# A change to a kernel

A Trainium2 kernel in raw Bass. Each change is traced through the code before it is run; then its result is given, and at the end why.

## The inputs

From the reference program:

~~~python
D_MODEL = 1024
BATCH = 1
SEQ = 512
DEPTH = 2
DEC_BATCH = 8
DEC_SEQ = 1
PAST_LEN = 1024
PAGE_SIZE = 128
N_HEADS = 16
HEAD_DIM = D_MODEL // N_HEADS
N_KV_HEADS = 4
GROUP = N_HEADS // N_KV_HEADS
ROPE_FRACTION = 4
ROPE_THETA = 500000.0
N_IDX_HEADS = 8
IDX_DIM = 64
TOPK_MAX = 256
D_FF = 2816
CONV_W = 3
Q_BLOCK = 128
N_MIXERS = 2
N_A_LAYERS = (DEPTH + 1) // 2
N_B_LAYERS = DEPTH // 2
EPS = 1e-6
FORGET_BIAS_MEAN = 4.0
QKV_COLS = (N_HEADS + 2 * N_KV_HEADS) * HEAD_DIM
IN_A_COLS = QKV_COLS + N_IDX_HEADS * IDX_DIM + IDX_DIM + N_IDX_HEADS
IN_B_COLS = QKV_COLS + N_HEADS
A_SPLITS = (N_HEADS * HEAD_DIM, (N_HEADS + N_KV_HEADS) * HEAD_DIM, QKV_COLS,
            QKV_COLS + N_IDX_HEADS * IDX_DIM, QKV_COLS + N_IDX_HEADS * IDX_DIM + IDX_DIM)
B_SPLITS = (N_HEADS * HEAD_DIM, (N_HEADS + N_KV_HEADS) * HEAD_DIM, QKV_COLS)
kernel_name = 'hybrid_dsa_fox_convffn_adaln_step'
~~~

The reference program's inputs, by name, type and shape:

~~~text
x_prompt: float32 [1, 512, 1024]
x_sample: float32 [8, 1, 1024]
cache_k_a: float32 [1, 80, 128, 4, 64]
cache_v_a: float32 [1, 80, 128, 4, 64]
cache_kidx_a: float32 [1, 80, 128, 64]
cache_k_b: float32 [1, 80, 128, 4, 64]
cache_v_b: float32 [1, 80, 128, 4, 64]
cache_logf_b: float32 [1, 80, 128, 16]
state_conv: float32 [2, 8, 2, 2816]
page_table: int32 [8, 8]
c_prompt: float32 [1, 1024]
c_sample: float32 [8, 1024]
w_ada: float32 [2, 1024, 6144]
b_ada: float32 [2, 6144]
g_mix: float32 [2, 1024]
g_ffn: float32 [2, 1024]
w_in_a: float32 [1, 1024, 2120]
w_o_a: float32 [1, 1024, 1024]
w_in_b: float32 [1, 1024, 1552]
b_f: float32 [1, 16]
w_o_b: float32 [1, 1024, 1024]
w_up: float32 [2, 1024, 5632]
conv_w: float32 [2, 3, 2816]
conv_b: float32 [2, 2816]
w_down: float32 [2, 2816, 1024]
g_final: float32 [1024]
~~~

## The kernel

This version passes the check below. Parts that the changes do not touch are left out, as marked.

~~~python
from contextlib import ExitStack
import numpy as np
import concourse.bass as bass
from concourse import mybir
F32 = mybir.dt.float32
F32R = mybir.dt.float32r
I32 = mybir.dt.int32
ALU = mybir.AluOpType
ACT = mybir.ActivationFunctionType
AX = mybir.AxisListType
ds = bass.ds
P = 128
D = 1024
SEQ = 512
NS = 8
TOK = SEQ + NS
HT = TOK // 2
KC = D // P
NH, NKV, HD = 16, 4, 64
# ... lines 20 to 32 left out
QT = SEQ // P
# ... lines 34 to 39 left out
CC = 9
PC = 256
R = 4
HK = 4
K_ID, K_ROT, K_COS, K_SIN = 0, 128, 256, 256 + TOK
# ... lines 45 to 85 left out
GROUPS = [(0, FC - 16), (FC - 16, 8), (FC - 8, 8)]
# ... lines 87 to 120 left out
def used(sec, i, j, h=1):
    return half_no(sec, i, j, h) + 3
# ... lines 123 to 125 left out
STORES = [6, 9, 15, 18, 19]
def build(nc, I, O):
    with ExitStack() as ctx:
        def sb(name, shape, dt=F32):
            return ctx.enter_context(nc.sbuf_tensor(name, shape, dt))[tuple(slice(0, n) for n in shape)]
        sems = {}
        def S(name):
            if name not in sems:
                sems[name] = ctx.enter_context(nc.semaphore(name))
            return sems[name]
        ps = ctx.enter_context(nc.psum_tensor("ps", [P, 8, 512], F32))
        def pair(p, rows=P, lo=0):
            return ps[lo:lo + rows, 2 * p:2 * p + 2, 0:HT]
        const = sb("const", [P, K_N])
        ident = const[:, K_ID:K_ID + P]
        swap = const[:, K_ROT:K_ROT + P]
        diag16 = const[:, K_D16:K_D16 + NS]
        ones = sb("ones", [P, P])
        zeros = sb("zeros", [P, P])
        epsc = sb("epsc", [P, 1])
# ... lines 146 to 149 left out
        xT = sb("xT", [P, KC, TOK])
# ... lines 151 to 154 left out
        hH, hL = shared(("hH", [P, KC, TOK], F32R), ("hL", [P, KC, TOK], F32R))
        kmore = sb("kmore", [P, 2 * KC * TOK])
        wH = sb("wH", [P, 2, HK, PC], F32R)
        wL = sb("wL", [P, 2, HK, PC], F32R)
        cT = sb("cT", [P, KC, 32])
        vT = sb("vT", [P, 40])
        badaT = sb("badaT", [P, DEPTH * NADA])
        cwT = sb("cwT", [P, FC, 40])
        cs0 = sb("cs0", [P, DEPTH, FC, NS])
# ... lines 164 to 170 stand in the diff
        scrap = sb("scrap", [1, 2])
        scrap2 = sb("scrap2", [1, 1])
        A_N = 19900
        arena = sb("arena", [P, A_N])
        at = [0]
        def part(n, reset=None):
            if reset is not None:
                at[0] = reset
            a = arena[:, at[0]:at[0] + n]
            at[0] += n
            assert at[0] <= A_N, at[0]
            return a
        hT = arena[:, A_N - KC * TOK:A_N].rearrange("p (k t) -> p k t", k=KC)
# ... lines 184 to 241 left out
        zg = part(5 * NH)
        gT = part(FC * TOK, 0).rearrange("p (k t) -> p k t", k=FC)
        aS = part(2 * (TOK + 2)).rearrange("p (b t) -> p b t", b=2)
# ... lines 245 to 252 stand in the diff
        def panel_ready(pe, sec, i, j):
            s, _, full = fill(sec, i, j)
            pe.wait_ge(S(full_name(sec, s)), full)
# ... lines 256 to 258 left out
        def slot_free(sp, sec, i, j):
            s, before, _ = fill(sec, i, j)
            sp.wait_ge(S(f"ring_free{s}"), before)
# ... lines 262 to 276 left out
        class Chain:
# ... lines 278 to 280 left out
            def link(self, ins):
                Chain.n += 1
                ins.then_inc(S("dve_step"), 1)
                self.eng.wait_ge(S("dve_step"), Chain.n)
        pool_n = [0]
        def in_turn(pool, ins):
            pool_n[0] += 1
            ins.then_inc(S("pool_step"), 1)
            pool.wait_ge(S("pool_step"), pool_n[0])
        ENG = ("pe", "act", "dve", "pool")
        phase_n = {e: 0 for e in ENG}
        def phase_end(eng, me):
            phase_n[me] += 1
            eng.drain().then_inc(S(f"phase_{me}"), 1)
            for e in ENG:
                if e != me:
                    eng.wait_ge(S(f"phase_{e}"), phase_n[me])
        def settle(dve, n=0):
            dve.memset(scrap[0:1, n:n + 1], 0.0)
        def load_panel(sp, sec, i, j, w, k0, nk, c0, cols=PC):
            s = slot_free(sp, sec, i, j)
            src = w.rearrange("(k p) c -> p k c", p=P)[:, k0:k0 + nk, ds(c0, cols)]
            sp.dma_start(panel_view(s, cols)[:, 0:nk, :], src).then_inc(S(f"ring_full{s}"), 16)
# ... lines 304 to 316 left out
        def _(sp):
            sp.dma_start(cload[0:1, :], I["c_prompt"]).then_inc(S("in_vec"), 16)
            sp.dma_start(cload[1:CC, :], I["c_sample"]).then_inc(S("in_vec"), 16)
            sp.dma_start(vrow[0:DEPTH * NADA, :], I["b_ada"].rearrange("l (m p) -> (l m) p", p=P)).then_inc(S("in_vec"), 16)
            for n, g in enumerate(("g_mix", "g_ffn")):
                sp.dma_start(vrow2[16 * n:16 * n + 16, :], I[g].rearrange("l (m p) -> (l m) p", p=P)).then_inc(S("in_vec"), 16)
            sp.dma_start(vrow2[32:40, :], I["g_final"].rearrange("(m p) -> m p", p=P)).then_inc(S("in_vec"), 16)
            sp.dma_start(const[:, :], I["const"]).then_inc(S("in_const"), 16)
# ... lines 325 to 333 left out
            for l in range(DEPTH):
# ... lines 335 to 347 left out
                with sp.Fori(0, 5) as i:
                    for j in range(4):
                        load_panel(sp, f"up{l}", i, j, I["w_up"][l], 0, KC, (i * 2 + (1 + j // 2)) * PC + (j % 2) * FF)
                        if l == 0 and j % 2 == 1:
                            for x in range(j - 1, j + 1):
                                load_panel(sp, "ada1", i, x, I["w_ada"][1], 0, KC, (i * 4 + (NUP + 2 + x - NADA // 2)) * PC)
# ... lines 354 to 359 stand in the diff
                act.wait_ge(S(full_name(sec, s)), full)
            act.wait_ge(S("w_used"), half_no(sec, i, j, h) + 1)
            act.activation(wH[:, h, 0:nk, 0:cols], panel_view(s)[:, HK * h:HK * h + nk, 0:cols], ACT.Copy).then_inc(S("w_hi"), 1)
        def split_low(eng, sec, i, j, h, nk=HK, cols=PC, sem="w_lo"):
            s, _, _ = fill(sec, i, j)
            eng.wait_ge(S("w_hi"), half_no(sec, i, j, h) + 1)
            eng.tensor_tensor(wL[:, h, 0:nk, 0:cols], panel_view(s)[:, HK * h:HK * h + nk, 0:cols],
                              wH[:, h, 0:nk, 0:cols].bitcast(F32), ALU.subtract).then_inc(S(sem), 1)
        def half_ready(pe, sec, i, j, h):
            s, _, _ = fill(sec, i, j)
# ... lines 370 to 388 stand in the diff
                half_ready(pe, sec, i, j, h)
                mm_half(pe, h, pairs, HK * h, HK, h == 0, h == 1, wait)
        def ada_panel(pe, sec, i, j, bank):
# ... lines 392 to 402 left out
        def ada_row(act, sec, i, j, x, bank):
            s, before, _ = fill(sec, i, j)
            act.wait_ge(S(f"ring_free{s}"), before + 1)
            act.activation(sq[:, x % 2, 0:PC], ps[:, bank, 0:PC], ACT.Copy).then_inc(S("ad_row"), 1)
        def ada_result(act, n, bank):
            act.wait_ge(S("ad_turn"), n + 1)
            for m in range(2):
                mt, c = n * 2 + m, CC * m
                ins = act.activation(ada[:, ds(mt, 1), :].rearrange("p o c -> p (o c)"), ps[:, bank, c:c + CC], ACT.Identity,
                                     bias=badaT[:, ds(mt, 1)])
# ... lines 413 to 430 left out
        def x_done(eng, n, kc):
            if n % 2 == 1:
# ... lines 433 to 446 stand in the diff
                    split_high(act, NEXT[n], 0, 0, kc // 4)
                if kc >= 2:
                    act.wait_ge(S("rms_sum"), n * KC + kc - 1)
                x_done(act, n, kc)
# ... lines 451 to 502 stand in the diff
        def tiles_in(l, pn):
            return sum(1 for tile in TILES[l] if tile[0] == pn)
# ... lines 505 to 518 left out
        def pe_head(pe, l):
            tag, sec = f"hd{l}", f"head{l}"
            T = TILES[l]
            for t in range(len(T) + 2):
# ... lines 523 to 538 left out
                if 0 <= u < len(T) and turned(l, u):
# ... lines 540 to 547 left out
                    pe.transpose(ps[0:NS, 7, 0:rows], src[0:rows, SEQ:TOK], ident[0:rows, 0:rows]).then_inc(S(f"{tag}_tr"), 1)
        def act_head(act, l):
            tag = f"hd{l}"
            T = TILES[l]
            def tok_major(t):
# ... lines 553 to 558 left out
                dst = lf[0:NS, QT, :] if kind == "fg" else new[0:NS, c0:c0 + rows]
                act.activation(dst, ps[0:NS, 7, 0:rows], ACT.Copy).then_inc(S(f"{tag}_tok"), 1)
            sec = f"head{l}"
            for t in range(len(T) + 2):
# ... lines 563 to 569 stand in the diff
                        u = t - 3
                        if upto(rotates, l, u):
# ... lines 572 to 577 left out
                    act.activation(v520(raw[0:rows, t % 3, :]), pair(t % 2, rows), ACT.Copy).then_inc(S(f"{tag}_raw"), 1)
# ... lines 579 to 584 left out
            for src, new, name in ((ktok, knew, "k"), (Vt, vnew, "v")):
                act.dma_start(O[f"{name}_{x}_p"].rearrange("(t p) c -> p t c", p=P), src).then_inc(S("stores"), 16)
                act.dma_start(O[f"{name}_{x}_s"], new[0:NS, :]).then_inc(S("stores"), 16)
            if l == 0:
                act.dma_start(O["kidx_p"].rearrange("(t p) c -> p t c", p=P), ikw[:, :, 0:HD]).then_inc(S("stores"), 16)
                act.dma_start(O["kidx_s"], ikws[0:NS, 0:HD]).then_inc(S("stores"), 16)
        def dve_head(dve, l):
            tag = f"hd{l}"
            T = TILES[l]
            ch = Chain(dve)
# ... lines 595 to 601 stand in the diff
                rows = HD if T[t][3] == "ikw" else P
                dve.wait_ge(S(f"{tag}_raw"), t + 1)
# ... lines 604 to 615 left out
                dve.tensor_tensor(out, sq[0:rows, 0, :], sq[0:rows, 1, :], ALU.add).then_inc(S(f"{tag}_fm"), 1)
# ... lines 617 to 637 left out
        def pe_score(pe):
# ... lines 639 to 649 left out
            def dots(b):
# ... lines 651 to 653 left out
                for e in range(2):
                    lo = HD * e
# ... lines 656 to 658 left out
            for u in range(NPAIR):
# ... lines 660 to 663 left out
                for o in range(2):
                    lo = HD * o
# ... lines 666 to 674 left out
            pe.transpose(ps[0:64, 2, 0:NS], iwx[0:NS, :], ident[0:NS, 0:NS]).then_inc(S("sk_iwt"), 1)
# ... lines 676 to 684 left out
        def act_score(act):
            def keys(b):
                if b == 0:
                    act.wait_ge(S("stores"), 16 * STORES[0])
                act.wait_ge(S("sk_turn"), b + 1)
                act.wait_ge(S("sk_dots"), b + 1)
                act.activation(ikb[:, b % 2, :], ps[:, 4 + b % 2, :], ACT.Copy).then_inc(S("sk_evac"), 1)
# ... lines 692 to 700 left out
            act.activation(iwbd[0:64, :], ps[0:64, 2, 0:NS], ACT.Copy).then_inc(S("sk_iwbd"), 1)
# ... lines 702 to 707 left out
            act.activation(scs[0:NS, 0:PAST].rearrange("p (a c) -> p a c", a=2), ps[0:NS, 0:2, :], ACT.Copy).then_inc(S("sk_scs"), 1)
            act.activation(scs[0:NS, PAST:PAST + 1], ps[0:NS, 2, 16:17], ACT.Copy).then_inc(S("sk_scs"), 1)
# ... lines 710 to 718 left out
        def dve_score(dve):
            ch = Chain(dve)
            dve.tensor_tensor(iwx[0:NS, :].rearrange("p (b h) -> p b h", h=NIH), const[0:NS, K_E8:K_E8 + 64].rearrange("p (b h) -> p b h", h=NIH),
                              ikws[0:NS, HD:72].unsqueeze(1).to_broadcast([NS, NS, NIH]), ALU.mult).then_inc(S("sk_iwx"), 1)
# ... lines 723 to 745 left out
        def act_logf(act):
# ... lines 747 to 750 left out
            act.activation(e, e, ACT.Exp, scale=-1.0).then_inc(S("lf_act"), 1)
            act.wait_ge(S("lf_act"), 2)
            act.activation(e, e, ACT.Ln, bias=ones[:, 0:1]).then_inc(S("lf_act"), 1)
            act.wait_ge(S("lf_done"), 1)
            act.dma_start(O["logf_p"].rearrange("(t p) c -> p t c", p=P), lf[:, 0:QT, :]).then_inc(S("stores"), 16)
# ... lines 756 to 1033 left out
        def pool_attn(pool, l):
# ... lines 1035 to 1037 left out
            for g in range(NKV):
                n, half = g + l * NKV, 64 * (g % 2)
# ... lines 1040 to 1050 left out
            pool.wait_ge(S("w_used"), used(f"q{l}", 3, 0))
            for x in range(4):
                gather_rows(pool, late_keys(x).rearrange("p j c -> p (j c)"), K, 4 + x).then_inc(S(f"late_k{x}"), 16)
        def pe_samp(pe, l):
# ... lines 1055 to 1084 left out
            for n in range(4):
                half, s = n // 2, n % 2
# ... lines 1087 to 1096 left out
            pe.transpose(ps[0:NS, 2, 0:P], pnx, ident).then_inc(S("sp_ptr"), 1)
# ... lines 1098 to 1114 left out
            pe.matmul(ps[:, 7, :], zeros, const[:, 0:512], start=False, stop=True).then_inc(S("sp_ov"), 1)
# ... lines 1116 to 1119 left out
        def keys(eng, copy, l, m):
            eng.wait_ge(S("sp_kbt"), m + 1 + 16 * l)
            eng.wait_ge(S("sp_qkb"), m // 4 + 1 + 4 * l)
            copy(vmore[:, m % 4 * 512:m % 4 * 512 + 512], ps[:, KB_BANKS[m % 6], :]).then_inc(S(f"sp_kb{m % 2}"), 1)
        def act_samp(act, l):
# ... lines 1125 to 1129 left out
            act.activation(ssm[:, 4:5], ssm[:, 0:1], ACT.Exp, bias=ssm[:, 2:3], scale=SCALE).then_inc(S("sp_e"), 1)
            act.wait_ge(S("sp_ptr"), 1 + 2 * l)
            act.activation(PTs[:, 0:4, :].rearrange("p j c -> p (j c)"), ps[:, 0, :], ACT.Copy).then_inc(S("sp_pts"), 1)
            act.wait_ge(S("sp_ptr"), 2 + 2 * l)
            act.activation(pnT[0:NS, :], ps[0:NS, 2, 0:P], ACT.Copy).then_inc(S("sp_pts"), 1)
            for h in range(2):
                act.activation(hH[:, HK * h:HK * h + HK, 0:SEQ], OT[:, HK * h:HK * h + HK, 0:SEQ], ACT.Copy).then_inc(S("o_hi"), 1)
# ... lines 1137 to 1144 left out
        def o_low(dve, l, n, cols):
            k = slice(0, KC) if n == 2 else slice(HK * n, HK * n + HK)
            dve.wait_ge(S("o_hi"), 3 * l + n + 1)
            dve.tensor_tensor(hL[:, k, cols], OT[:, k, cols], hH[:, k, cols].bitcast(F32), ALU.subtract).then_inc(S("o_lo"), 1)
        def dve_samp(dve, l):
# ... lines 1150 to 1158 left out
            dve.tensor_scalar(ssm[:, 2:3], ssm[:, 1:2], -SCALE, None, ALU.mult).then_inc(S("sp_nm"), 1)
            dve.wait_ge(S("sp_e"), 2 + 2 * l)
            dve.tensor_scalar(pnx, diag16, ssm[:, 4:5], None, ALU.mult).then_inc(S("sp_pb"), 1)
# ... lines 1162 to 1188 left out
        def pe_out(pe, l):
            for j in range(4):
                for h in range(2):
                    half_ready(pe, f"o{l}", 0, j, h)
                    if j == 0:
                        pe.wait_ge(S("o_lo"), 3 * l + 3)
                    if j >= 2 and h == 0:
# ... lines 1196 to 1202 stand in the diff
                for h in range(2):
                    split_high(act, f"o{l}", 0, j, h)
        def dve_out(dve, l):
            ch = Chain(dve)
            o_low(dve, l, 2, slice(SEQ, TOK))
            for j in range(5):
                if j < 4:
# ... lines 1210 to 1217 stand in the diff
            tag = f"up{l}"
            def two(sec, i, q, k, wait=None):
                pe.wait_ge(S("up_afree"), k * 2 + (l * FC + 2))
                if l == 0:
                    pe.wait_ge(S("ad_out"), k * 2 + NUP)
                mm_panel(pe, sec, i, 2 * q, (0, 2), wait)
# ... lines 1224 to 1237 left out
                mm_tile(pe, 1, 1, 3, HK, HK, False, True).then_inc(S("w_used"), 1)
# ... lines 1239 to 1251 left out
        def act_up(act, l):
            tag = f"up{l}"
            def out(f, t):
# ... lines 1255 to 1258 left out
                act.activation(v520(aS[:, t, 2:2 + TOK]), pair(2 * t), ACT.Copy).then_inc(S("up_afree"), 1)
                act.wait_ge(S("up_afree"), f + (l * FC + 3))
                cw = cwT[:, fr, :].rearrange("p o c -> p (o c)")
                act.activation(cvA[:, t, 0:SEQ], aS[:, t, 0:SEQ], ACT.Identity, scale=cw[:, 20 * l + 16:20 * l + 17],
                               bias=cw[:, 20 * l + 19:20 * l + 20]).then_inc(S("up_c1"), 1)
            def silu(f, t):
# ... lines 1265 to 1271 stand in the diff
                    out(k * 2 + t, t)
                split_high(act, *nxt, 0)
# ... lines 1274 to 1287 left out
            for q in range(NCV):
                n = min(4, FC - 4 * q)
                act.wait_ge(S("up_cvt"), l * NCV + q + 1)
                act.activation(cvrow[0:10, 4 * q * P:(4 * q + n) * P], ps[0:10, 6 + q % 2, 0:n * P], ACT.Copy).then_inc(S("up_cvo"), 1)
            act.wait_ge(S("up_cvo"), l * NCV + NCV)
            act.dma_start(O["conv_p"][l], cvrow[0:2, :]).then_inc(S("stores"), 16)
            act.dma_start(O["conv_s"][l, :, 1, :], cvrow[2:10, :]).then_inc(S("stores"), 16)
            act.dma_start(O["conv_s"][l, :, 0, :], I["state_conv"][l, :, 1, :]).then_inc(S("stores"), 16)
        def dve_up(dve, l):
            tag = f"up{l}"
            def conv(f, t):
# ... lines 1299 to 1302 left out
                dve.scalar_tensor_tensor(out=cvA[:, t, 0:SEQ], in0=aS[:, t, 1:SEQ + 1], scalar=w1, in1=cvA[:, t, 0:SEQ],
                                         op0=ALU.mult, op1=ALU.add).then_inc(S("up_c2"), 1)
# ... lines 1305 to 1307 left out
                dve.scalar_tensor_tensor(out=cvA[:, t, 0:SEQ], in0=aS[:, t, 2:SEQ + 2], scalar=w2, in1=cvA[:, t, 0:SEQ],
                                         op0=ALU.mult, op1=ALU.add).then_inc(S("up_c3"), 1)
            def gates(done, k):
                dve.wait_ge(S("w_used"), done)
                for t in range(2):
                    f = k * 2 + t
                    dve.wait_ge(S("up_silu"), l * FC + f + 1)
# ... lines 1315 to 1321 stand in the diff
                for t in range(2):
                    conv(k * 2 + t, t)
                lows(*nxt)
                gates(used(sec, i, 2 * q + 1), k)
# ... lines 1326 to 1341 left out
        def pe_down(pe, l):
            tag = f"dn{l}"
            for i in range(2):
                for n in range(len(GROUPS)):
                    for q in range(2):
# ... lines 1347 to 1350 left out
                        for h, nk in halves_of(n):
                            half_ready(pe, tag, i, 2 * n + q, h)
                            if q == 0:
# ... lines 1354 to 1360 stand in the diff
                act.wait_ge(S("up_bfree"), l * FC + 2 + g0 + nk)
            act.activation(hH[:, HK * h:HK * h + nk, :], gT[:, g0:g0 + nk, :], ACT.Copy).then_inc(S("g_hi"), 1)
        def dve_group(dve, l, i, n, h):
            g0, nk = GROUPS[n][0] + HK * h, halves_of(n)[h][1]
# ... lines 1365 to 1367 left out
        def act_down(act, l):
            tag = f"dn{l}"
            for i in range(2):
                for n in range(len(GROUPS)):
                    for q in range(2):
                        for h, nk in halves_of(n):
                            if (i, n, q) > (0, 0, 0):
                                split_high(act, tag, i, 2 * n + q, h, nk)
                            if q == 0 and (i, n, h) > (0, 0, 0):
                                act_group(act, l, i, n, h)
        def dve_down(dve, l):
# ... lines 1379 to 1387 stand in the diff
                    residual(dve, link, l, 5, m, 2 * q + t).then_inc(S(f"{tag}_free"), 1)
                    dve.wait_ge(S(f"{tag}_free"), m + 5)
            for i in range(2):
                for n in range(len(GROUPS)):
                    for q in range(2):
                        for h, nk in halves_of(n):
                            if (i, n, q) > (0, 0, 0):
                                split_low(dve, tag, i, 2 * n + q, h, nk)
                            if q == 0 and (i, n, h) > (0, 0, 0):
                                dve_group(dve, l, i, n, h)
                            if i == 1 and n == q == h == 0:
# ... lines 1399 to 1405 stand in the diff
            pe.wait_ge(S("in_vec"), 96)
            for kc in range(KC):
                pe.transpose(ps[:, 0, kc * CC:kc * CC + CC], cload[0:CC, kc * P:kc * P + P], ident[0:CC, 0:CC])
            pe.transpose(ps[:, 1, 0:96], vrow[0:96, :], ident[0:96, 0:96])
            pe.transpose(ps[:, 1, 96:136], vrow2[0:40, :], ident[0:40, 0:40]).then_inc(S("pr_vec"), 1)
            pe.wait_ge(S("in_x"), 32)
            for kc in range(KC):
# ... lines 1413 to 1417 left out
                pe.transpose(ps[:, b + 1, 0:NS], xsload[0:NS, kc * P:kc * P + P], ident[0:NS, 0:NS]).then_inc(S("pr_x"), 1)
# ... lines 1419 to 1426 left out
            pe.wait_ge(S("rms_rt"), 1)
            pe_ada(pe, "ada0a", 8, 0)
            phase_end(pe, "pe")
            for l in range(DEPTH):
# ... lines 1431 to 1436 stand in the diff
                    pe_score(pe)
                    pe_ada(pe, "ada0b", NSC, 8)
                else:
                    pe_logf(pe)
                phase_end(pe, "pe")
                pe_attn(pe, l)
                phase_end(pe, "pe")
                pe_samp(pe, l)
# ... lines 1445 to 1463 stand in the diff
        def _(act):
            act.dma_start(xload, I["x_prompt"][0].rearrange("(t p) d -> p t d", p=P)).then_inc(S("in_x"), 16)
            act.dma_start(xsload[0:NS, :], I["x_sample"].rearrange("b o d -> (b o) d")).then_inc(S("in_x"), 16)
# ... lines 1467 to 1474 left out
            act.activation(cT[:, :, 0:CC], ps[:, 0, 0:KC * CC].rearrange("p (k c) -> p k c", k=KC), ACT.Silu).then_inc(S("pr_silu"), 1)
            act.activation(badaT[:, :], ps[:, 1, 0:96], ACT.Copy)
            act.activation(vT[:, :], ps[:, 1, 96:136], ACT.Copy)
            for kc in range(KC):
                act.wait_ge(S("pr_x"), kc + 1)
                act.activation(xT[:, kc, 0:SEQ], ps[:, 2 + 2 * (kc % 2), :], ACT.Copy).then_inc(S("pr_xe"), 1)
                act.activation(xT[:, kc, SEQ:TOK], ps[:, 3 + 2 * (kc % 2), 0:NS], ACT.Copy).then_inc(S("pr_xe"), 1)
# ... lines 1482 to 1488 left out
            for h in range(2):
                split_high(act, "head0", 0, 0, h)
# ... lines 1491 to 1497 stand in the diff
                    act_score(act)
                    act_ada(act, "ada0b", NSC, 8)
                else:
                    act_logf(act)
                phase_end(act, "act")
                act_attn(act, l)
                phase_end(act, "act")
                act_samp(act, l)
# ... lines 1506 to 1537 stand in the diff
            ch = Chain(dve)
            dve.memset(epsc[:, :], EPS)
            dve.memset(ones[:, :], 1.0)
            dve.memset(zeros[:, :], 0.0)
# ... lines 1542 to 1559 left out
            for h in range(2):
                split_low(dve, "head0", 0, 0, h)
            phase_end(dve, "dve")
# ... lines 1563 to 1569 stand in the diff
                phase_end(dve, "dve")
                if l == 0:
# ... lines 1572 to 1577 left out
                phase_end(dve, "dve")
                dve_samp(dve, l)
                phase_end(dve, "dve")
# ... lines 1581 to 1600 stand in the diff
                if l == 1:
                    pool.wait_ge(S("rms_ri"), 3)
                in_turn(pool, pool.memset(Qz[:, :, :, :], 0.0))
# ... lines 1604 to 1625 left out
                phase_end(pool, "pool")
                pool_samp(pool, l)
                phase_end(pool, "pool")
                for t in range(2):
# ... lines 1630 to 1636 stand in the diff
    c = np.zeros((P, K_N), f)
    c[:, K_ID:K_ID + P] = np.eye(P, dtype=f)
    half = HD // 4 // 2
# ... lines 1640 to 1677 left out
def kernel(**inputs):
# ... lines 1679 to 1681 left out
    arrays, I, O = {}, {}, {}
    def give(name, a):
        a = np.ascontiguousarray(a)
        arrays[f"in_{name}"] = a
        I[name] = nc.dram_tensor(f"in_{name}", a.shape, mybir.dt.from_np(a.dtype), kind="ExternalInput").ap()
# ... lines 1687 to 1694 left out
    for name, shape, _ in _OUTS:
        O[name] = nc.dram_tensor(f"out_{name}", shape, F32, kind="ExternalOutput").ap()
# ... lines 1697 to 1699 left out
~~~

## The check

Each version is built for the chip and then run in the instruction-level simulator with its race detector on. The run must end, and the outputs must be finite and agree with the reference within bounds. A version can fail by a data race, a semaphore race, a deadlock, NaN or inf, wrong values, a read of memory that it has not written, or a refusal by the build. The simulator fills memory that was never written with NaN and refuses most reads of bytes that still belong to an earlier tile.

## Change 1, to the kernel above

~~~diff
--- before.py
+++ after.py
@@ -164,7 +164,7 @@
         ada = sb("ada", [P, DEPTH * NADA, CC])
         modA = sb("modA", [P, KC, CC])
         sq = sb("sq", [P, 2, TOK])
-        rt = sb("rt", [P, TOK])
+        rs = sb("rs", [P, 8])
         bfb = sb("bfb", [P, NH])
         small = sb("small", [P, 64])
         tmp8 = sb("tmp8", [P, NS])
@@ -245,8 +245,7 @@
         cvA = part(2 * TOK).rearrange("p (b t) -> p b t", b=2)
         acv = part(FC * 10).rearrange("p (k t) -> p k t", k=FC)
         cvrow = part(FF)
-        ytok = part(2 * D, 0).rearrange("p (b d) -> p b d", b=2)
-        ysam = part(D)
+        ytok = part((QT + 1) * D, 0).rearrange("p (b d) -> p b d", b=QT + 1)
         def v520(a):
             return a.rearrange("p (a t) -> p a t", a=2)
         block = ctx.enter_context(nc.Block())
@@ -354,6 +353,15 @@
                 with sp.Fori(0, 2) as i:
                     for j in range(6):
                         load_panel(sp, f"dn{l}", i, j, I["w_down"][l], *GROUPS[j // 2], (i * 2 + j % 2) * PC)
+            for t in range(QT + 1):
+                for half in range(2):
+                    sp.wait_ge(S(f"fi_y{half}"), t + 1)
+                if t < QT:
+                    sp.dma_start(O["y_p"][t * P:t * P + P, :], ytok[:, t, :]).then_inc(S("y_out"), 16)
+                else:
+                    sp.dma_start(O["y_s"], ytok[P - NS:P, t, :]).then_inc(S("y_out"), 16)
+            sp.wait_ge(S("stores"), 16 * STORES[3])
+            sp.wait_ge(S("y_out"), 16 * (QT + 1))
         def split_high(act, sec, i, j, h, nk=HK, cols=PC):
             s, _, full = fill(sec, i, j)
             if h == 0:
@@ -370,19 +378,27 @@
             pe.wait_ge(S("w_lo"), half_no(sec, i, j, h) + 1)
             if h == 1:
                 pe.sem_inc(S(f"ring_free{s}"), 1)
-        def mm_tile(pe, h, t, p, k0, nk, first, last, wait=None):
+        def mm_chunk(pe, h, t, p, k0, kc, first, last):
+            for n, (w, mov) in enumerate(((wH, hH), (wH, hL), (wL, hH))):
+                for half in range(2):
+                    ins = pe.matmul(ps[:, 2 * p + half, 0:HT], w[:, h, kc, t * P:t * P + P],
+                                    mov[:, k0 + kc, half * HT:half * HT + HT], start=(first and n == 0), stop=(last and n == 2))
+            return ins
+        def mm_tile(pe, h, t, p, k0, nk, first, last):
             for kc in range(nk):
-                if wait is not None:
+                ins = mm_chunk(pe, h, t, p, k0, kc, first and kc == 0, last and kc == nk - 1)
+            return ins
+        def mm_half(pe, h, pairs, k0, nk, first, last, wait=None, mid=None):
+            if wait is None:
+                for t, p in enumerate(pairs):
+                    ins = mm_tile(pe, h, t, p, k0, nk, first, last)
+                    if t == 0 and mid is not None:
+                        ins.then_inc(S(mid), 1)
+            else:
+                for kc in range(nk):
                     wait(k0 + kc)
-                for n, (w, mov) in enumerate(((wH, hH), (wH, hL), (wL, hH))):
-                    for half in range(2):
-                        ins = pe.matmul(ps[:, 2 * p + half, 0:HT], w[:, h, kc, t * P:t * P + P],
-                                        mov[:, k0 + kc, half * HT:half * HT + HT],
-                                        start=(first and kc == 0 and n == 0), stop=(last and kc == nk - 1 and n == 2))
-            return ins
-        def mm_half(pe, h, pairs, k0, nk, first, last, wait=None):
-            for t, p in enumerate(pairs):
-                ins = mm_tile(pe, h, t, p, k0, nk, first, last, wait if t == 0 else None)
+                    for t, p in enumerate(pairs):
+                        ins = mm_chunk(pe, h, t, p, k0, kc, first and kc == 0, last and kc == nk - 1)
             ins.then_inc(S("w_used"), 1)
         def mm_panel(pe, sec, i, j, pairs, wait=None):
             for h in range(2):
@@ -433,14 +449,23 @@
                 eng.wait_ge(S(f"o{n // 2}_res"), kc + 1)
             elif n:
                 eng.wait_ge(S(f"dn{n // 2 - 1}_free"), 4 + kc + 1)
+        LANES = (0, P, 2 * P, 3 * P, TOK - P)
         def pe_rms(pe, n, tiles=range(KC)):
             x_done(pe, n, 4)
             for kc in tiles:
+                if kc == 0:
+                    pe.matmul(ps[:, 0, 0:5], zeros, ones[:, 0:5], start=True, stop=False)
                 pe.wait_ge(S("rms_sq"), n * KC + kc + 1)
-                for half in range(2):
-                    ins = pe.matmul(ps[:, half, 0:HT], ones[:, :], sq[:, kc % 2, half * HT:half * HT + HT],
-                                    start=(kc == 0), stop=(kc == KC - 1))
+                for g, t0 in enumerate(LANES):
+                    ins = pe.matmul(ps[:, 0, g:g + 1], sq[:, kc % 2, t0:t0 + P], ones[:, 0:1], start=False, stop=False)
+                if kc == KC - 1:
+                    ins = pe.matmul(ps[:, 0, 0:5], zeros, ones[:, 0:5], start=False, stop=True)
                 ins.then_inc(S("rms_sum"), 1)
+        def pe_spread(pe, n):
+            pe.wait_ge(S("rms_ri"), n + 1)
+            for g in range(QT):
+                pe.matmul(ps[:, 6, g * P:g * P + P], rs[:, g:g + 1].to_broadcast([P, P]), ident, start=True, stop=True)
+            pe.matmul(ps[:, 7, 0:NS], rs[:, QT:QT + 1].to_broadcast([P, P]), ident[:, P - NS:P], start=True, stop=True).then_inc(S("rms_row"), 1)
         def act_rms(act, n):
             for kc in range(KC):
                 if n in NEXT and kc in (2, 6):
@@ -451,52 +476,52 @@
                 act.activation(sq[:, kc % 2, :], xT[:, kc, :], ACT.Square).then_inc(S("rms_sq"), 1)
             act.activation(scrap2[0:1, :], epsc[0:1, :], ACT.Sqrt)
             act.wait_ge(S("rms_sum"), n * KC + KC)
-            act.activation(v520(rt[:, :]), pair(0), ACT.Sqrt, bias=epsc[:, 0:1], scale=1.0 / D).then_inc(S("rms_rt"), 1)
+            act.activation(rs[:, 0:5], ps[:, 0, 0:5], ACT.Sqrt, bias=epsc[:, 0:1], scale=1.0 / D).then_inc(S("rms_rt"), 1)
         def dve_rms(dve, n):
             if n in NEXT:
                 for h in range(2):
                     split_low(dve, NEXT[n], 0, 0, h)
             dve.wait_ge(S("rms_rt"), n + 1)
-            dve.reciprocal(rt[:, :], rt[:, :]).then_inc(S("rms_ri"), 1)
-            dve.wait_ge(S("rms_ri"), n + 1)
-        def normed(eng, n, kc):
-            eng.tensor_tensor(hT[:, kc, :], xT[:, kc, :], rt[:, :], ALU.mult).then_inc(S("rms_t"), 1)
-        def pool_normed(pool, n):
-            pool.wait_ge(S("rms_ri"), n + 1)
+            dve.reciprocal(rs[:, 0:5], rs[:, 0:5]).then_inc(S("rms_ri"), 1)
+        def act_mod(act, n, shift, ahead):
             for kc in range(KC):
-                normed(pool, n, kc)
-        def act_mod(act, n, shift):
-            for kc in range(KC + 1):
-                if kc < KC:
-                    act.wait_ge(S("rms_t"), n * KC + kc + 1)
-                    if kc == 0:
-                        act.wait_ge(S("rms_mod"), n + 1)
-                    act.activation(hT[:, kc, 0:SEQ], hT[:, kc, 0:SEQ], ACT.Identity, bias=shift[:, kc, 0:1], scale=modA[:, kc, 0:1])\
-                        .then_inc(S("rms_v"), 1)
-                if kc >= 1:
-                    act.wait_ge(S("rms_v"), n * KC + kc)
-                    act.wait_ge(S("rms_s"), n * KC + kc)
-                    act.activation(hH[:, kc - 1, :], hT[:, kc - 1, :], ACT.Copy).then_inc(S("rms_hi"), 1)
+                act.wait_ge(S("rms_t"), n * KC + kc + 1)
+                act.activation(hH[:, kc, 0:SEQ], hT[:, kc, 0:SEQ], ACT.Identity, bias=shift[:, kc, 0:1]).then_inc(S("rms_hi"), 1)
+                if kc == 0:
+                    act.wait_ge(S("rms_s"), n + 1)
+                    act.activation(hH[:, :, SEQ:TOK], hT[:, :, SEQ:TOK], ACT.Copy).then_inc(S("rms_his"), 1)
+                if kc == 6:
+                    split_high(act, *ahead, 0)
         def pool_mod(pool, n, shift):
-            pool.wait_ge(S("rms_mod"), n + 1)
-            for kc in range(KC):
-                hs = hT[:, kc, SEQ:TOK]
-                pool.wait_ge(S("rms_t"), n * KC + kc + 1)
-                in_turn(pool, pool.tensor_tensor(hs, hs, modA[:, kc, 1:CC], ALU.mult))
-                pool.tensor_tensor(hs, hs, shift[:, kc, 1:CC], ALU.add).then_inc(S("rms_s"), 1)
+            hs = hT[:, :, SEQ:TOK]
+            pool.wait_ge(S("rms_ts"), n + 1)
+            in_turn(pool, pool.tensor_tensor(hs, hs, modA[:, :, 1:CC], ALU.mult))
+            pool.tensor_tensor(hs, hs, shift[:, :, 1:CC], ALU.add).then_inc(S("rms_s"), 1)
         def dve_gain(dve, n, scale, gain):
             dve.scalar_tensor_tensor(out=modA[:, :, :], in0=scale, scalar=1.0, in1=gain.unsqueeze(2).to_broadcast([P, KC, CC]),
                                      op0=ALU.add, op1=ALU.mult).then_inc(S("rms_mod"), 1)
-        def dve_mod(dve, n):
+        def dve_mod(dve, n, shift, ahead):
+            dve.wait_ge(S("rms_row"), n + 1)
+            dve.wait_ge(S("rms_mod"), n + 1)
+            dve.tensor_tensor(hT[:, :, SEQ:TOK], xT[:, :, SEQ:TOK], ps[:, 7, 0:NS].unsqueeze(1).to_broadcast([P, KC, NS]), ALU.mult)\
+                .then_inc(S("rms_ts"), 1)
             for kc in range(KC + 2):
-                if n and kc < KC:
-                    normed(dve, n, kc)
+                if kc < KC:
+                    dve.scalar_tensor_tensor(out=hT[:, kc, 0:SEQ], in0=xT[:, kc, 0:SEQ], scalar=modA[:, kc, 0:1], in1=ps[:, 6, :],
+                                             op0=ALU.mult, op1=ALU.mult).then_inc(S("rms_t"), 1)
                 if kc >= 2:
-                    dve.wait_ge(S("rms_hi"), n * KC + kc - 1)
-                    dve.tensor_tensor(hL[:, kc - 2, :], hT[:, kc - 2, :], hH[:, kc - 2, :].bitcast(F32), ALU.subtract)\
+                    u = kc - 2
+                    dve.wait_ge(S("rms_hi"), n * KC + u + 1)
+                    dve.scalar_tensor_tensor(out=hL[:, u, 0:SEQ], in0=hT[:, u, 0:SEQ], scalar=shift[:, u, 0:1], in1=hH[:, u, 0:SEQ].bitcast(F32),
+                                             op0=ALU.add, op1=ALU.subtract).then_inc(S("rms_lo"), 1)
+                if kc == 2:
+                    dve.wait_ge(S("rms_his"), n + 1)
+                    dve.tensor_tensor(hL[:, :, SEQ:TOK], hT[:, :, SEQ:TOK], hH[:, :, SEQ:TOK].bitcast(F32), ALU.subtract)\
                         .then_inc(S("rms_lo"), 1)
+                if kc == KC:
+                    split_low(dve, *ahead, 0)
         def split_input(pe, n):
-            return lambda kc: pe.wait_ge(S("rms_lo"), n * KC + kc + 1)
+            return lambda kc: pe.wait_ge(S("rms_lo"), n * (KC + 1) + kc + 2)
         TILES = [[(0, 0, P, "k"), (0, P, P, "k"), (1, 0, P, "v"), (1, P, P, "v"), (2, 0, 72, "ikw"),
                   (3, 0, P, "iq"), (3, P, P, "iq"), (4, 0, P, "iq"), (4, P, P, "iq")],
                  [(0, 0, P, "k"), (0, P, P, "k"), (1, 0, P, "v"), (1, P, P, "v"), (2, 0, NH, "fg")]]
@@ -563,7 +588,7 @@
                 if t < len(T):
                     pn, m0, rows, _ = T[t]
                     ahead = pn + 1 <= T[-1][0]
-                    if m0 == 0 and ahead:
+                    if m0 == 0 and ahead and pn:
                         split_high(act, sec, 0, pn + 1, 0, HK, head_cols(l, pn + 1))
                     act.wait_ge(S("w_used"), used(sec, 0, pn))
                     if t >= 3:
@@ -595,7 +620,7 @@
             for t in range(len(T)):
                 pn = T[t][0]
                 if T[t][1] == 0 and pn + 1 <= T[-1][0]:
-                    for h in range(2):
+                    for h in range(0 if pn else 1, 2):
                         split_low(dve, f"head{l}", 0, pn + 1, h, HK, head_cols(l, pn + 1))
                 if not rotates(l, t):
                     continue
@@ -1196,7 +1221,7 @@
                         pe.wait_ge(S(f"o{l}_res"), 2 * j - 2)
                     if j == 3 and h == 1:
                         pe_rms(pe, 2 * l + 1, range(HK))
-                    mm_half(pe, h, (2 * j % 4, 2 * j % 4 + 1), HK * h, HK, h == 0, h == 1)
+                    mm_half(pe, h, (2 * j % 4, 2 * j % 4 + 1), HK * h, HK, h == 0, h == 1, mid="o_mid" if (j, h) == (3, 1) else None)
         def act_out(act, l):
             act.activation(hH[:, :, SEQ:TOK], OT[:, :, SEQ:TOK], ACT.Copy).then_inc(S("o_hi"), 1)
             for j in range(4):
@@ -1210,8 +1235,11 @@
                     for h in range(2):
                         split_low(dve, f"o{l}", 0, j, h)
                 if j >= 1:
-                    dve.wait_ge(S("w_used"), used(f"o{l}", 0, j - 1))
                     for m in (2 * j - 2, 2 * j - 1):
+                        if m == KC - 2:
+                            dve.wait_ge(S("o_mid"), l + 1)
+                        else:
+                            dve.wait_ge(S("w_used"), used(f"o{l}", 0, j - 1))
                         residual(dve, ch.link, l, 2, m, m % 4).then_inc(S(f"o{l}_res"), 1)
                         dve.wait_ge(S(f"o{l}_res"), m + 1)
         def pe_up(pe, l):
@@ -1265,7 +1293,7 @@
                 act.wait_ge(S("up_c3"), f + (3 + l * FC))
                 act.activation(cvA[:, t, :], cvA[:, t, :], ACT.Silu).then_inc(S("up_silu"), 1)
             def two(sec, i, q, k, nxt):
-                for h in range(2):
+                for h in range(1 if sec == f"{tag}h" else 0, 2):
                     split_high(act, sec, i, 2 * q + 1, h)
                 act.wait_ge(S("w_used"), used(sec, i, 2 * q))
                 for t in range(2):
@@ -1315,7 +1343,7 @@
                     dve.tensor_tensor(v520(gT[:, ds(f, 1), :].rearrange("p o t -> p (o t)")), pair(2 * t + 1), v520(cvA[:, t, :]), ALU.mult)\
                         .then_inc(S("up_bfree"), 1)
             def lows(sec, i, j):
-                for h in range(2):
+                for h in range(1 if (sec, j) == (f"{tag}h", 1) else 0, 2):
                     split_low(dve, sec, i, j, h)
             def two(sec, i, q, k, nxt):
                 lows(sec, i, 2 * q + 1)
@@ -1354,7 +1382,8 @@
                                 pe.wait_ge(S("g_lo"), i * 6 + (12 * l + 2 * n + h + 1))
                             if (i, n, q, h) == (1, 2, 1, 1):
                                 pe_rms(pe, 2 * l + 2, range(HK))
-                            mm_half(pe, h, (2 * q, 2 * q + 1), HK * h, nk, n == 0 and h == 0, n == 2 and h == 1)
+                            mm_half(pe, h, (2 * q, 2 * q + 1), HK * h, nk, n == 0 and h == 0, n == 2 and h == 1,
+                                    mid="dn_mid" if (i, n, q, h) == (1, 2, 1, 1) else None)
         def act_group(act, l, i, n, h):
             g0, nk = GROUPS[n][0] + HK * h, halves_of(n)[h][1]
             if i == 0:
@@ -1379,9 +1408,12 @@
             tag = f"dn{l}"
             dve_group(dve, l, 0, 0, 0)
             def sums(i, q):
-                dve.wait_ge(S("w_used"), used(tag, i, 4 + q))
                 for t in range(2):
                     m = i * 4 + q * 2 + t
+                    if m == KC - 2:
+                        dve.wait_ge(S("dn_mid"), l + 1)
+                    else:
+                        dve.wait_ge(S("w_used"), used(tag, i, 4 + q))
                     def link(ins, m=m):
                         ins.then_inc(S(f"{tag}_dve"), 1)
                         dve.wait_ge(S(f"{tag}_dve"), m + 1)
@@ -1399,7 +1431,15 @@
                                 sums(0, 1)
                 sums(i, 0)
             sums(1, 1)
-        FIN_GROUPS = 2 * QT + 2
+        FIN_GROUPS = 2 * (QT + 1)
+        FIN_BANKS = (1, 2, 3, 4, 5, 6, 7, 1, 2, 3)
+        def final_out(copy, eng, half):
+            eng.wait_ge(S("rms_ri"), 5)
+            for t in range(QT + 1):
+                n = 5 * half + t
+                eng.wait_ge(S("fi_t"), n + 1)
+                lo = 0 if t < QT else 96
+                copy(ytok[lo:P, t, half * 512:half * 512 + 512], ps[lo:P, FIN_BANKS[n], :], rs[lo:P, t:t + 1]).then_inc(S(f"fi_y{half}"), 1)
         @block.tensor
         def _(pe):
             pe.wait_ge(S("in_const"), 16)
@@ -1431,6 +1471,7 @@
                 if l == 1:
                     pe.wait_ge(S("rms_rt"), 3)
                     pe.wait_ge(S("dn0_free"), 4 + KC)
+                pe_spread(pe, 2 * l)
                 pe_head(pe, l)
                 phase_end(pe, "pe")
                 if l == 0:
@@ -1445,19 +1486,21 @@
                 phase_end(pe, "pe")
                 pe_out(pe, l)
                 pe_rms(pe, 2 * l + 1, range(HK, KC))
+                pe_spread(pe, 2 * l + 1)
                 pe_up(pe, l)
                 pe_down(pe, l)
                 pe_rms(pe, 2 * l + 2, range(HK, KC))
-            phase_end(pe, "pe")
             for n in range(FIN_GROUPS):
-                t, half = n // 2, n % 2
-                if n >= 4:
-                    pe.wait_ge(S("fi_y"), n - 3)
+                half, t = n // 5, n % 5
+                bank = FIN_BANKS[n]
                 for k in range(4):
-                    if t < QT:
-                        ins = pe.transpose(ps[:, n % 4, k * P:k * P + P], hT[:, 4 * half + k, t * P:t * P + P], ident)
-                    else:
-                        ins = pe.transpose(ps[0:NS, n % 4, k * P:k * P + P], hT[:, 4 * half + k, SEQ:TOK], ident)
+                    kc = 4 * half + k
+                    pe.wait_ge(S("fi_x"), kc + 1)
+                    if n == 3:
+                        pe.wait_ge(S("dn1_free"), 4 + KC)
+                    if n >= 7:
+                        pe.wait_ge(S("fi_y0"), n - 6)
+                    ins = pe.transpose(ps[:, bank, k * P:k * P + P], hT[:, kc, LANES[t]:LANES[t] + P], ident)
                 ins.then_inc(S("fi_t"), 1)
             phase_end(pe, "pe")
         @block.scalar
@@ -1491,7 +1534,7 @@
             phase_end(act, "act")
             for l in range(DEPTH):
                 base = l * NADA
-                act_mod(act, 2 * l, ada[:, base:base + KC, :])
+                act_mod(act, 2 * l, ada[:, base:base + KC, :], (f"head{l}", 0, 1))
                 act_head(act, l)
                 phase_end(act, "act")
                 if l == 0:
@@ -1506,32 +1549,12 @@
                 phase_end(act, "act")
                 act_out(act, l)
                 act_rms(act, 2 * l + 1)
-                act_mod(act, 2 * l + 1, ada[:, base + 3 * KC:base + 4 * KC, :])
+                act_mod(act, 2 * l + 1, ada[:, base + 3 * KC:base + 4 * KC, :], (f"up{l}h", 0, 1))
                 act_up(act, l)
                 act_down(act, l)
                 act.wait_ge(S("stores"), 16 * STORES[2 * l + 1])
                 act_rms(act, 2 * l + 2)
-            for kc in range(KC):
-                act.wait_ge(S("rms_t"), 4 * KC + kc + 1)
-                act.activation(hT[:, kc, :], hT[:, kc, :], ACT.Identity, scale=vT[:, 32 + kc:33 + kc])
-            phase_end(act, "act")
-            for n in range(FIN_GROUPS):
-                t, half = n // 2, n % 2
-                act.wait_ge(S("fi_t"), n + 1)
-                if t < QT:
-                    if t >= 2 and half == 0:
-                        act.wait_ge(S(f"fi_out{t % 2}"), 16 * (t // 2))
-                    act.activation(ytok[:, t % 2, half * 512:half * 512 + 512], ps[:, n % 4, :], ACT.Copy).then_inc(S("fi_y"), 1)
-                    if half == 1:
-                        act.wait_ge(S("fi_y"), n + 1)
-                        act.dma_start(O["y_p"][t * P:t * P + P, :], ytok[:, t % 2, :]).then_inc(S(f"fi_out{t % 2}"), 16)
-                else:
-                    act.activation(ysam[0:NS, half * 512:half * 512 + 512], ps[0:NS, n % 4, :], ACT.Copy).then_inc(S("fi_y"), 1)
-            act.wait_ge(S("fi_y"), FIN_GROUPS)
-            act.dma_start(O["y_s"], ysam[0:NS, :]).then_inc(S("stores"), 16)
-            act.wait_ge(S("fi_out0"), 32)
-            act.wait_ge(S("fi_out1"), 32)
-            act.wait_ge(S("stores"), 16 * STORES[4])
+            final_out(lambda out, x, r: act.activation(out, x, ACT.Copy, scale=r), act, 0)
             phase_end(act, "act")
         @block.vector
         def _(dve):
@@ -1563,7 +1586,7 @@
             for l in range(DEPTH):
                 base = l * NADA
                 dve_gain(dve, 2 * l, ada[:, base + KC:base + 2 * KC, :], vT[:, 8 * l:8 * l + 8])
-                dve_mod(dve, 2 * l)
+                dve_mod(dve, 2 * l, ada[:, base:base + KC, :], (f"head{l}", 0, 1))
                 if l == 1:
                     dve.wait_ge(S("in_bf"), 16)
                 dve_head(dve, l)
@@ -1581,20 +1604,17 @@
                 dve_out(dve, l)
                 dve_gain(dve, 2 * l + 1, ada[:, base + 4 * KC:base + 5 * KC, :], vT[:, 16 + 8 * l:24 + 8 * l])
                 dve_rms(dve, 2 * l + 1)
-                dve_mod(dve, 2 * l + 1)
+                dve_mod(dve, 2 * l + 1, ada[:, base + 3 * KC:base + 4 * KC, :], (f"up{l}h", 0, 1))
                 dve_up(dve, l)
                 dve_down(dve, l)
                 dve_rms(dve, 2 * l + 2)
-            for kc in range(KC):
-                normed(dve, 4, kc)
-            phase_end(dve, "dve")
+            final_out(lambda out, x, r: dve.tensor_scalar(out, x, r, None, ALU.mult), dve, 1)
             phase_end(dve, "dve")
         @block.gpsimd
         def _(pool):
             for name in CREDITED:
                 pool.sem_inc(S(name), 1)
             phase_end(pool, "pool")
-            pool_normed(pool, 0)
             phase_end(pool, "pool")
             for l in range(DEPTH):
                 base = l * NADA
@@ -1630,7 +1650,9 @@
                     pool.memset(aS[:, t, 0:2], 0.0)
                 pool_mod(pool, 2 * l + 1, ada[:, base + 3 * KC:base + 4 * KC, :])
                 pool_up(pool, l)
-            phase_end(pool, "pool")
+            for kc in range(KC):
+                pool.wait_ge(S("dn1_free"), 4 + kc + 1)
+                pool.tensor_scalar(hT[:, kc, :], xT[:, kc, :], vT[:, 32 + kc:33 + kc], None, ALU.mult).then_inc(S("fi_x"), 1)
             phase_end(pool, "pool")
 def _constants():
     f = np.float32
~~~

### Trace

1. The hunks, in order.
- `rt` [P,TOK] becomes `rs` [P,8]; SBUF use falls.
- `ytok` becomes five blocks of `D` at arena column 0; `ysam` goes.
- `sp` gains the y stores, with `fi_y0`, `fi_y1`, `y_out` and a wait on `STORES[3]`.
- `mm_tile` loses `wait`. `mm_chunk` and an interleaved `mm_half` arrive, with an optional `mid` increment.
- `pe_rms` sums squares into columns 0:5 of bank 0. `pe_spread` fills banks 6 and 7.
- `act_rms`, `dve_rms`, `act_mod`, `pool_mod` and `dve_mod` are reworked: `rms_t`, `rms_ts`, `rms_s`, `rms_hi`, `rms_his`, `rms_lo`, and an early split of panel 1, half 0.
- Head and up skip that early split half.
- `o_mid` and `dn_mid` let residual 6 start earlier.
- The final stage: banks 1 to 7 then 1 to 3, `final_out` on two engines, pool writes `hT` with `fi_x`, and one `phase_end` is dropped per compute engine.

2. Sum of squares. `LANES` = 0, 128, 256, 384, 392. Each matmul has stationary `sq[:, kc % 2, t0:t0 + P]` (K=128, M=128) and moving `ones[:, 0:1]`, so column g holds one sum per token. The opening zero matmul with `start=True` clears bank 0's bits and sets columns 0:5; the later ones add, as the Trainium skill's PSUM page describes. Lane 4 puts tokens 512 to 519 on partitions 120 to 127. The count of `rms_sum` stays one per kc.

3. Does the opening matmul, now ahead of the `rms_sq` wait, hit a reader of bank 0? For n=1, `x_done(pe, n, 4)` waits `o0_res` >= 5, so residual 4 (pair 0, banks 0 and 1) is done. For n=2 and 4 the wait is `dn_free` >= 9, and m=4 brings it to 9. For n=0 no wait is printed in `x_done`; the ordering against the `Silu` read and the `zeros` memset rests on left-out lines (1413 to 1426). It stays open.

4. `pe_spread`. The stationary operand `rs[:, g:g + 1].to_broadcast([P, P])` times `ident` gives rs[t] in every row. Bank 7 takes `ident[:, P - NS:P]`, tokens 512 to 519. Is pair 3 still being read? For n >= 1, `rms_ri` comes from the vector engine after its residual 7, whose completion is awaited through `o{l}_res` or `dn_free`; for n=0 no residual comes before it, and the `phase_end` calls order the earlier readers. Closed. Later overwriting of banks 6 and 7: a first panel that uses `split_input` waits `rms_lo` up to n*9+9, after all the vector engine's reads of them.

5. `rms_lo` count. Vector trip kc=2 increments for u=0 and then for the sample columns (2); u=1 gives 3; u=7 gives 9. `n * (KC + 1) + kc + 2` at kc=0 is 2 and at kc=7 is 9. It agrees. Each wait is taken before both tiles of a chunk, and the two tiles own different banks, so interleaving their groups clears nobody's bits.

6. Could the early split deadlock? Act at kc=6 splits half number 2, needing `w_used` >= 3, that is half 0 used. PE needs `rms_lo` to n*9+5 for kc=3, from vector trip 5, which needs `rms_hi` for u=3. Act has passed that. Vector trip 8 needs `rms_hi` for u=6, issued before the split, then `w_hi`. `rms_his` needs `rms_s`, which needs `rms_ts`, issued before the vector loop. No cycle.

7. Are halves counted once? Head: act skips h=0 at pn=0, and vector starts at h=1 for pn=0. Up: act skips h=0 for any q of section `up{l}h`, vector only for j=1. The Fori covers 5*2 = 10 of the 11 pairs of tiles, so `up{l}h` holds one pair, q=0. They match.

8. Arithmetic. `hT` is x*modA*rs; `hH` is `Identity` with bias shift; `hL` is (hT + shift) - hH. The sample columns go through pool, whose read of `modA` is ordered by the vector's `rms_mod` wait before `rms_ts`. Right.

9. `o_mid`: with j=3, h=1, tile t=0 writes pair 2 and residual 6 reads m % 4 = 2. Tile 1 writes pair 3 and residual 7 still waits `w_used`. `dn_mid` is the same with m=6. Closed.

10. Final banks. n=0,1,2 use banks 1,2,3. `pe_rms` of n=4 has waited `rms_sq` for kc=7, behind act's `x_done`, so residuals 4 and 5 are finished. n=3 (bank 4) waits `dn1_free` >= 12. n=7,8,9 reuse 1,2,3 after `fi_y0` >= 1,2,3. Closed. `ytok` covers columns 0 to 5119, over `gT`; both writers wait `rms_ri` >= 5, after the down groups. Closed.

11. Now the pool write: `pool.wait_ge(S("dn1_free"), 4 + kc + 1)` then `pool.tensor_scalar(hT[:, kc, :], xT[:, kc, :], ...)`. Which bytes is `hT`? It starts at `A_N - KC * TOK` = 19900 - 4160 = 15740. What else lives there in layer 1? `gT` 0 to 11440 (22*520), `aS` to 12484 (1044), `cvA` to 13524 (1040), `acv` to 13744 (220), `cvrow` to 16560 (2816). So `cvrow` columns 15740 to 16559 coincide with `hT` kc=0 in full and 300 columns of kc=1, on partitions 0 to 9.

12. Who reads `cvrow`? `act.dma_start(O["conv_p"][l], cvrow[0:2, :])` and `act.dma_start(O["conv_s"][l, :, 1, :], cvrow[2:10, :])`, both signalling `stores`. Their completion is waited by act at `act.wait_ge(S("stores"), 16 * STORES[2 * l + 1])`, 18 stores for l=1, after `act_down` and before `act_rms(act, 4)`.

13. Does pool inherit that wait? For kc=0 it needs `dn1_free` >= 5, given by residual m=0 in `sums(0, 0)`, in the first half of down. That follows act's splits and the matmuls, but act's splits follow only the issue of the store, not its completion. Residual 0 comes before act reaches the stores wait; residual 1, for kc=1, likewise. `sp`'s new wait on `STORES[3]` sits at the very end and orders nothing for pool. The removed code wrote `hT` by `normed(dve, 4, kc)` after `rms_rt` >= 5, which act signals only after its stores wait. That link went with the block.

14. Could another printed wait cover it? The conv stores of layer 1 are numbers 16 to 18, and 18 is reached only when all are done. The printed waits on it are act's and `sp`'s. The Trainium skill's DMA page says that data movement is known complete only at the full semaphore increment. Nothing printed orders the DMA's read of `cvrow` before pool's write. In time the DMA probably ends well earlier, but a race detector judges order.

15. Phases: each compute engine drops exactly one `phase_end` near the end, so the counts match. Stores total 18 now that `y_s` moves to `y_out`; `sp` waits 16*5 = 80 there. Closed.

16. Weighing. Most of the rewrite holds: counts, banks and values agree. The fault is the pool write of `hT` kc 0 and 1 over `cvrow` while the layer 1 conv stores may still be reading. It is missing order on every schedule, even where the bytes would come out right. The left-out ordering of the n=0 zero matmul is a lesser risk of the same class. The forecast is a data race.

Verdict before the run: it fails with a data race (chance of passing: 12 in 100).

### Result

The version failed with a data race.

~~~text
RaceCondition: Single-core race (core 0)
WRITE(arena) without proper synchronization with prior op READ(arena) that updates stores to 256, but this WRITE only waited on stores >= 240. The prior op is SDMA packets on HWDGE queue of Activation (qActDynamicHW) engines 0,1 (#25 on engine 0).
Prior Instruction I-10882 : ACT DMACopy wait:S[up_cvo]>=12 out=[dt.float32@out_conv_p_set+5632:[[2816, 2], [1, 2816]]] in=[dt.float32@arena_set+13744:[[19900, 2], [1, 2816]]] queue=qActDynamicHW mode=Copy oob_is_err=True cce_op=AluOpType.bypass single_packet=False ant_dge_precooked=True  update:S[stores]+=16
Current Instruction I-14153 :  PL TensorScalarPtr wait:S[dn1_free]>=5 out=[dt.float32@arena_set+15740:[[19900, 128], [1, 520]]] in=[dt.float32@xT_set:[[4160, 128], [1, 520]], dt.float32@vT_set+32:[[40, 128], [1, 1]]] op0=AluOpType.mult reverse0=False op1=AluOpType.bypass reverse1=False apply_transpose=False is_tensor_scalar_addr=False is_scalar_tensor_tensor=False is_tensor_tensor_scan=False negate_second_output=False  update:S[fi_x]++1
~~~

## Trying a fix

Steps 11 to 14 found this fault. I-14153 is pool's first `hT` write (column 15740, `dn1_free` >= 5). I-10882 is the `conv_p` store reading `cvrow` (13744) and raising `stores` to 256; pool had only 240. Pool needs 288, `16 * STORES[3]`, before its loop.

~~~diff
--- before.py
+++ after.py
@@ -1651,4 +1651,5 @@
                 pool_mod(pool, 2 * l + 1, ada[:, base + 3 * KC:base + 4 * KC, :])
                 pool_up(pool, l)
+            pool.wait_ge(S("stores"), 16 * STORES[3])
             for kc in range(KC):
                 pool.wait_ge(S("dn1_free"), 4 + kc + 1)
~~~

With `stores` at 288 all 18 transfers have completed, so both reads of `cvrow` precede every write of `hT`. The activation queue issues the conv stores without needing pool's final loop, so no waiting cycle appears, and 288 is the semaphore's last value. The remaining risk is a later fault in the final stage that the early stop hid, such as a bank or `ytok` reuse, or wrong values; the printed waits look complete. Chance of passing: 85 in 100.

The patched version passed the check.

The run confirms that waiting for the layer 1 stores closes the reported race in the simulator; the patched version was not run on a chip. The patch cures the fault. It gives up some overlap: only kc 0 and 1 of `hT` share columns with `cvrow`, yet all eight writes now wait, and for the `state_conv` copy too. Writing kc 2 to 7 first, ahead of the wait, would narrow it, but `pe.wait_ge(S("fi_x"), kc + 1)` counts the writes in the order of kc, so those waits would have to change too (not run).

## Why change 1 failed

The deciding rule is the Trainium skill's DMA page: only the full semaphore increment says that a transfer has landed. Before the change, `normed(dve, 4, kc)` ran after `rms_rt` >= 5, which act signalled only behind `16 * STORES[2 * l + 1]`. A chip has no other order here, so late reads could put `hT` values into `conv_p` or `conv_s`.

The trace in hindsight. The forecast was right, and by the real cause. Steps 11 to 13 decided it, and step 14's numbering of the stores holds too.

Step 3 rested on left-out lines for the n=0 zero matmul. The patched version passed with that matmul unchanged, so the doubt closes for the checker. The same pass supports the counts and bank reuse of steps 5 to 7, 9 and 10 in the simulator only.

To carry over. When a write to a shared arena moves to another engine with a finer wait, compare the column ranges with every buffer that an outstanding DMA store still reads. Then look for a wait on that store's full semaphore count in the new engine's chain, since the old chain may have held it.
